# One modulated transformer block with two attention groups and sixteen routed experts

A Trainium2 kernel in raw Bass, and a series of changes to it. Each change is traced through the code, then its result is given.

The kernel computes modulation vectors, normalises and projects five 128-token tiles, runs two groups of attention heads, and adds the gated output projection back to `xr`. The result is normalised and modulated again into `h2T`, router logits are formed per tile, and each of 16 experts takes its top tokens (64 of the sample, 16 of the prompt). Per expert, gpsimd gathers rows by index, the tensor engine multiplies by gate, up and down weights, the scalar engine applies Silu, the vector engine multiplies and weighs, and gpsimd scatters back with an add. The sync engine streams weights through six ring slots plus slots 6 and 7, which hold the gate weights of odd experts. Every engine runs its own program, ordered against the others only by counted semaphores, and the eight banks of `ps` are shared by three engines.

## The inputs

The reference program's inputs, by name, type and shape:

~~~text
x_prompt: float32 [1, 128, 1024]
x_sample: float32 [1, 512, 1024]
cache_a_k: float32 [1, 1, 128, 2, 64]
cache_a_v: float32 [1, 1, 128, 2, 64]
cache_b_k: float32 [1, 1, 128, 2, 64]
cache_b_v: float32 [1, 1, 128, 2, 64]
c: float32 [1, 1024]
c_ctx: float32 [1024]
w_ada: float32 [1, 1024, 6144]
b_ada: float32 [1, 6144]
g_pre_attn: float32 [1, 1024]
w_in: float32 [1, 1024, 1536]
g_qa: float32 [1, 64]
g_ka: float32 [1, 64]
sink_b: float32 [1, 8]
w_out: float32 [1, 1024, 1024]
g_post_attn: float32 [1, 1024]
g_pre_ffn: float32 [1, 1024]
w_router: float32 [1, 1024, 16]
w_gate: float32 [1, 16, 1024, 1024]
w_up: float32 [1, 16, 1024, 1024]
w_down: float32 [1, 16, 1024, 1024]
g_post_ffn: float32 [1, 1024]
~~~

## The kernel

This version passes the check below. Parts that the changes do not touch are left out, as marked.

~~~python
from contextlib import ExitStack
import numpy as np
import concourse.bass as bass
from concourse import mybir
F32 = mybir.dt.float32
I32 = mybir.dt.int32
U32 = mybir.dt.uint32
ALU = mybir.AluOpType
ACT = mybir.ActivationFunctionType
AX = mybir.AxisListType
P = 128
D = 1024
KC = D // P
CTX = 128
LAT = 512
TILES = (CTX + LAT) // P
LT = LAT // P
TOK = CTX + LAT
DH = 64
HEADS = 8
PAIRS = HEADS // 2
E = 16
CAP_L = 2 * LAT // E
CAP_C = 2 * CTX // E
CPAD = 32
HALF = D // 2
QUART = D // 4
N_MOD = 6
EPS = 1e-6
SLOTS = 6
UNIT = 4096
NEG = -1e30
CTX_ROWS = 4 * CTX + 4 * (CPAD - CAP_C)
UNITS = ([("ada", m, h) for m in (0, 1) for h in (0, 1)] + [("win", s, 0) for s in range(3)]
         + [("ada", m, h) for m in (2, 3, 4, 5) for h in (0, 1)] + [("wout", 0, h) for h in (0, 1)])
UNIT_SLOT = [1, 2, 3, 4, 5, 0, 1, 2, 3, 4, 2, 3, 4, 2, 3, 4, 5]
ADA_AFTER = {2: 2, 5: 3, 8: 4, 11: 5}
MODS = (0, 1, 2, 3, 4, 5)
COLS = {0: 0, 1: 1, 3: 2, 4: 3}
OUT_ORDER = [1, 2, 3, 4, 0]
HEAD_UNITS = ([(0, h, t) for t in range(TILES) for h in range(HEADS)]
              + [(1, h, t) for t in OUT_ORDER for h in range(HEADS)])
A_UNITS = TILES * HEADS
OUT_STEPS = {2: (0, 3), 3: (3, 6), 4: (6, 9), 5: (9, 12), 6: (12, 14), 7: (14, 16)}
def slot_of(u):
    return UNIT_SLOT[u]
def unit_before(u, s):
    return max((v for v in range(u) if slot_of(v) == s), default=None)
def key_parts(g, t):
    if t == 0:
        return [(0, TOK, CTX)]
    if g == 0:
        return [(0, 0, 512), (512, 512, TOK - 512)]
    lo, hi = max(0, t - 2), min(LT - 1, t)
    return [(0, 0, CTX), (CTX, CTX + lo * P, (hi + 1 - lo) * P)]
def key_count(g, t):
    return sum(n for _, _, n in key_parts(g, t))
def value_blocks(g, t):
    if t == 0:
        return [4]
    if g == 0:
        return [-1, 0, 1, 2, 3]
    return [-1] + list(range(max(0, t - 2), min(LT - 1, t) + 1))
def build(nc, A, out):
    ctx = ExitStack()
    with ctx:
        def sb(name, n, dt=F32):
            return ctx.enter_context(nc.sbuf_tensor(name, [P, n], dt))
        def sem(name):
            return ctx.enter_context(nc.semaphore(name))
        def dram(name, shape):
            return nc.dram_tensor(name, shape, F32, kind="Internal").ap()
# ... lines 73 to 94 left out
        def ring_slot(s):
            if s >= SLOTS:
                return reg2_qt[:, (s - SLOTS) * UNIT:(s - SLOTS + 1) * UNIT]
            return ring[:, s * UNIT:(s + 1) * UNIT]
# ... lines 99 to 119 left out
        gate_rows = qt[:, 3072:3072 + 2 * D].rearrange("p (c n) -> p c n", c=2)
        cmod = colmod[:, :].rearrange("p (m c k) -> p m c k", m=4, c=2)
        modq = mod[:, :].rearrange("p (m n) -> p m n", m=N_MOD)
        ss1, ms1, rs1 = small[:, 0:5], small[:, 5:10], small[:, 10:15]
        sso, mso, rso = small[:, 15:20], small[:, 20:25], small[:, 25:30]
        ss2, ms2, rs2 = small[:, 30:35], small[:, 35:40], small[:, 40:45]
        ssh, msh, rsh = small[:, 45:53], small[:, 53:61], small[:, 61:69]
        mx, negm, den, rden, esink = (small[:, 69 + 2 * i:71 + 2 * i] for i in range(5))
        lmax, lsum, lrec = small[:, 80:85], small[:, 85:90], small[:, 90:95]
        ssf, msf, rsf = small[:, 95:100], small[:, 100:105], small[:, 105:110]
        logit = kt[:, 0:80].rearrange("p (t e) -> p t e", t=TILES)
        expl = kt[:, 80:160].rearrange("p (t e) -> p t e", t=TILES)
        aff = kt[0:E, 256:256 + TOK]
        vals_l, vals_c = kt[0:E, 1024:1024 + CAP_L], kt[0:E, 1088:1088 + CAP_C]
        idxu_l = kt[0:E, 1104:1104 + CAP_L].bitcast(U32)
        idxu_c = kt[0:E, 1168:1168 + CAP_C].bitcast(U32)
        idxf_l, idxf_c = kt[0:E, 1184:1184 + CAP_L], kt[0:E, 1248:1248 + CAP_C]
        lists = kt[0:E, 1280:1280 + 4 * P].rearrange("e (a r) -> e a r", a=4)
        row_l = kt[:, 1800:1800 + E + 2].bitcast(I32)
        row_c = kt[:, 1820:1820 + E + 2].bitcast(I32)
        g_l, g_c = kt[:, 1840:1840 + E], kt[:, 1856:1856 + E]
        get_l, get_c = kt[:, 1872:1873].bitcast(I32), kt[:, 1873:1874].bitcast(I32)
        put_l, put_c = kt[:, 1874:1875].bitcast(I32), kt[:, 1875:1876].bitcast(I32)
        xg_l, xg_c = reg1[:, 0:512], reg1[:, 512:768]
        xT_l = [v.rearrange("p (j h s) -> p j h s", j=4, h=2) for v in (reg1[:, 768:1280], kt[:, 2048:2560])]
        xT_c = [v.rearrange("p (j q s) -> p j q s", j=2, q=4) for v in (reg1[:, 1280:1536], kt[:, 2560:2816])]
        s_l, s_c = reg1[:, 1536:2048], reg1[:, 2048:2304]
        a_l, a_c = reg1[:, 2304:2816], reg1[:, 2816:3072]
        aT_l = reg1[:, 3072:3584].rearrange("p (j h s) -> p j h s", j=4, h=2)
        aT_c = reg1[:, 3584:3840].rearrange("p (j q s) -> p j q s", j=2, q=4)
        y_l, y_c = reg1[:, 3840:4352], reg1[:, 4352:4608]
        squares = x_in
        zeros = qt[:, 0:QUART]
        rows_l, rows_c = dram("rows_l", [2 * LAT, HALF]), dram("rows_c", [CTX_ROWS, QUART])
        sum_l, sum_c = dram("sum_l", [2 * LAT, HALF]), dram("sum_c", [CTX_ROWS, QUART])
        ps = ctx.enter_context(nc.psum_tensor("ps", [P, 8, 512], F32))
# ... lines 156 to 158 left out
        def scores_at(u):
            return two[u % 2] if u < A_UNITS else ps[:, u % 2, :]
# ... lines 161 to 203 left out
        N_EARLY = 6
        N_CONSTS = 17
        LOADS = [sum((2 if UNITS[v][:2] == ("win", 0) else 1) for v in range(len(UNITS)) if slot_of(v) == s)
# ... lines 207 to 209 left out
        def _(sp):
            sp.dma_start(cvec[:, :], A["c_columns"]).then_inc(cond_in, 16)
            freed = []
            n_half = n_ada = 0
# ... lines 214 to 224 left out
            for u, (kind, m, h) in enumerate(UNITS):
                dst = ring_slot(slot_of(u))
                before = unit_before(u, slot_of(u))
                if before is not None:
                    sp.wait_ge(*freed[before])
                if u == 2:
                    for t in range(TILES):
                        src = A["x_prompt"][0] if t == 0 else A["x_sample"][0, (t - 1) * P:t * P]
                        sp.dma_start(x_in[:, t, :], src).then_inc(x_loaded[t], 16)
                if kind == "ada":
                    src = A["w_ada"][0].rearrange("(p c) n -> p c n", c=KC)[:, 4 * h:4 * h + 4, m * D:(m + 1) * D]
                    sp.dma_start(dst.rearrange("p (c n) -> p c n", c=4), src).then_inc(slot_in[slot_of(u)], 16)
                elif kind == "win":
                    w = A["w_in"][0].rearrange("(c p) n -> p c n", p=P)
                    d = dst.rearrange("p (c n) -> p c n", c=KC)
                    if m == 0:
                        sp.dma_start(d[:, :, 0:256], w[:, :, 512:768]).then_inc(slot_in[slot_of(u)], 16)
                        sp.dma_start(d[:, :, 256:512], w[:, :, 1280:1536]).then_inc(slot_in[slot_of(u)], 16)
                    else:
                        first = 0 if m == 1 else 768
                        sp.dma_start(d, w[:, :, first:first + 512]).then_inc(slot_in[slot_of(u)], 16)
                else:
                    src = A["w_out"][0].rearrange("(c p) n -> p c n", p=P)[:, 4 * h:4 * h + 4, :]
                    sp.dma_start(dst.rearrange("p (c n) -> p c n", c=4), src).then_inc(slot_in[slot_of(u)], 16)
            sp.wait_ge(qkT_ready, 3 * TILES + 1)
            sp.wait_ge(ada_done, N_MOD)
            sp.dma_start(masks, A["window_masks"].rearrange("a p j -> p a j")).then_inc(masks_in, 16)
            for t in range(TILES):
                src = A["x_prompt"][0] if t == 0 else A["x_sample"][0, (t - 1) * P:t * P]
                sp.dma_start(xr[:, t, :], src).then_inc(x_again, 16)
            def expert_weight(e, kind, half, s):
                w = (A["w_gate"], A["w_up"], A["w_down"])[kind]
                src = w[0].rearrange("e (c p) n -> e p c n", p=P)[e][:, 4 * half:4 * half + 4, :]
                sp.dma_start(ring_slot(s).rearrange("p (c n) -> p c n", c=4), src).then_inc(slot_in[s], 16)
            for s in (1, 2, 3, 0, 4, 5):
                sp.wait_ge(*freed[unit_before(len(UNITS), s)])
                if s == 0:
                    sp.wait_ge(pv_done, len(HEAD_UNITS) // 2)
                expert_weight(0, s // 2, s % 2, s)
            sp.wait_ge(scores_done, len(HEAD_UNITS))
            sp.wait_ge(rows_stored, 16 * TILES)
            sp.wait_ge(xn_turned, 2 * TILES)
            for half in (0, 1):
                expert_weight(1, 0, half, SLOTS + half)
            def refill(e, kind, odd=False):
                used = ((gate_a, gate_b), (up_a, up_b), (down_a, down_b))[kind]
                for half in (0, 1):
                    sp.wait_ge(used[half], e - 1 if kind == 0 else e)
                    expert_weight(e, kind, half, SLOTS + half if odd else 2 * kind + half)
            refill(2, 0)
            with sp.Fori(0, E // 2 - 2) as pair:
                for odd in (0, 1):
                    refill(pair * 2 + odd + 1, 1)
                    refill(pair * 2 + odd + 3, 0, odd=not odd)
                    refill(pair * 2 + odd + 1, 2)
            for e in range(E - 3, E):
                refill(e, 1)
                if e + 2 < E:
                    refill(e + 2, 0, odd=True)
                refill(e, 2)
            sp.wait_ge(added_l, 16 * (E + 1))
            sp.wait_ge(added_c, 16 * (E + 1))
            for t in range(TILES):
                src = (sum_c[0:4 * CTX].rearrange("(p q) n -> p (q n)", q=4) if t == 0 else
                       sum_l[2 * (t - 1) * P:2 * t * P].rearrange("(p q) n -> p (q n)", q=2))
                sp.dma_start(total[:, t, :], src).then_inc(sum_in[t], 16)
        @block.tensor
        def _(pe):
            def landed(u):
                loads = sum((2 if UNITS[v][:2] == ("win", 0) else 1) for v in range(u + 1) if slot_of(v) == slot_of(u))
                pe.wait_ge(slot_in[slot_of(u)], 16 * loads)
            def unit_at(u, c):
                return ring_slot(slot_of(u)).rearrange("p (c n) -> p c n", c=c)
            ada_units = [u for u, x in enumerate(UNITS) if x[0] == "ada"]
            win_units = [u for u, x in enumerate(UNITS) if x[0] == "win"]
# ... lines 300 to 313 left out
            def mod_columns(n, m):
                pe.wait_ge(mod_ready, m + 1)
                if n:
                    pe.wait_ge(modcol_ready, n)
                for j in range(2):
                    last = pe.transpose(ps[:, 7, j * P:(j + 1) * P], modq[:, m, j * P:(j + 1) * P], ident[:, :])
                last.then_inc(modcol_done, 1)
# ... lines 321 to 324 left out
            def turn_x(c):
                if c >= 2:
                    pe.wait_ge(ht_ready, c - 1)
                    pe.wait_ge(htc_ready, c - 1)
                for t in range(TILES):
                    if c == 0:
                        pe.wait_ge(x_normed, t + 1)
                    o = ps[:, 5 + c % 2, 0:P] if t == 0 else ps[:, 2 + c % 2, (t - 1) * P:t * P]
                    last = pe.transpose(o, x_in[:, t, c * P:(c + 1) * P], ident[:, :])
                last.then_inc(xt_done, 1)
# ... lines 335 to 387 left out
            def scores(u):
                g, h, t = HEAD_UNITS[u]
                if u == 0:
                    pe.wait_ge(qkT_ready, 3 * TILES + 1)
                if u >= 2:
                    pe.wait_ge(exp_done, u - 1)
                for at, k0, n in key_parts(g, t):
                    last = pe.matmul(scores_at(u)[:, at:at + n], qT[:, 1 - g, h % 4, t * P:(t + 1) * P],
                                     kT[:, g, h // 4, k0:k0 + n], start=True, stop=True)
                last.then_inc(scores_done, 1)
            def turn_probs(u):
                g, h, t = HEAD_UNITS[u]
                pe.wait_ge(probs_ready, u + 1)
                if u == 0:
                    pe.wait_ge(mod_ready, N_MOD)
                if u:
                    pe.wait_ge(pT_ready, u)
                for b in range(key_count(g, t) // P):
                    last = pe.transpose(two[2][:, b * P:(b + 1) * P], probs[:, u % 2, b * P:(b + 1) * P], ident[:, :])
                last.then_inc(probs_turned, 1)
# ... lines 408 to 426 left out
            n_units = len(HEAD_UNITS)
            def cast_gate(n, r):
                cond, half = divmod(r, 2)
                k = 4 * n + r
                if n == 0:
                    bank = 2 + r % 2
                    if r == 0:
                        pe.wait_ge(gate_gained, 1)
                        pe.wait_ge(exp_done, A_UNITS)
                else:
                    bank = 4 + r % 2
                    if r == 0:
                        pe.wait_ge(gate_gained, 2)
                        pe.wait_ge(h2_ready, 2 * TILES)
                if r >= 2:
                    pe.wait_ge(gate_ready, k - 1)
                for q in (0, 1):
                    row = 32 * (2 * half + q) + cond
                    last = pe.matmul(ps[:, bank, q * QUART:(q + 1) * QUART],
                                     ident[:, row:row + 1].to_broadcast([P, P]), modq[:, (2, 5)[n], :],
                                     start=True, stop=True)
                last.then_inc(gate_cast, 1)
# ... lines 449 to 468 left out
            def turn_x1(o, half):
                t, n = OUT_ORDER[o], 2 * o + half
                after = o >= TILES - 2
                pe.wait_ge(xn_ready, o + 1)
                if 0 < n < 2 * TILES - 3:
                    pe.wait_ge(h2_ready, n)
                elif n == 2 * TILES - 3:
                    pe.wait_ge(pT_ready, n_units)
                elif n:
                    pe.wait_ge(h2_ready, n - 1)
                bank = 4 if after and half else 5
                for c in range(4):
                    last = pe.transpose(ps[:, bank, c * P:(c + 1) * P],
                                        xn[:, t, (4 * half + c) * P:(4 * half + c + 1) * P], ident[:, :])
                last.then_inc(xn_turned, 1)
            def route_logits(o):
                t = OUT_ORDER[o]
                pe.wait_ge(h2_ready, 2 * o + 2)
                if o == 0:
                    pe.wait_ge(attn_ready, n_units // 2)
                for c in range(KC):
                    last = pe.matmul(ps[:, 6 if t else 7, t * E:(t + 1) * E], h2T[:, c, t * P:(t + 1) * P],
                                     wr[:, c * E:(c + 1) * E], start=(c == 0), stop=(c == KC - 1))
                last.then_inc(router_done, 1)
            scores(0)
            scores(1)
# ... lines 495 to 508 left out
            project_out(4, 0, KC)
            for o in range(3):
                route_logits(o)
            turn_x1(3, 0)
            project_out(4, KC, KC + 4)
            turn_x1(3, 1)
            project_out(4, KC + 4, 2 * KC)
            route_logits(3)
            pe.wait_ge(aff_ready, 1)
            for t in range(1, TILES):
                last = pe.transpose(ps[0:E, 2, (t - 1) * P:t * P], expl[:, t, :], ident[:, :])
            last.then_inc(aff_turned, 1)
            turn_x1(4, 0)
            turn_x1(4, 1)
            route_logits(4)
            pe.wait_ge(aff_ready, 2)
            pe.transpose(ps[0:E, 3, 0:P], expl[:, 0, :], ident[:, :]).then_inc(aff_turned, 1)
            for r in range(4):
                cast_gate(1, r)
            pe.wait_ge(lists_ready, 1)
            for a in range(4):
                last = pe.transpose(ps[:, 7, a * E:(a + 1) * E], lists[:, a, :], ident[0:E, 0:E])
            last.then_inc(lists_turned, 1)
            G, U, GC, Y, YC, TX, TC, TA = (ps[:, b, :] for b in range(8))
            def turn_rows(n):
                pe.wait_ge(gathered_l, n * 16 + 16)
                pe.wait_ge(gathered_c, n * 16 + 16)
                for j in range(4):
                    pe.transpose(TX[:, j * P:(j + 1) * P], xg_l[:, j * P:(j + 1) * P], ident[:, :])
                for j in range(2):
                    last = pe.transpose(TC[:, j * P:(j + 1) * P], xg_c[:, j * P:(j + 1) * P], ident[:, :])
                last.then_inc(xe_turned, 1)
            def weight_in(s, e):
                pe.wait_ge(slot_in[s], e * 16 + 16 * (LOADS[s] + 1))
            def gate_in(half, pair, odd):
                if odd:
                    pe.wait_ge(slot_in[SLOTS + half], pair * 16 + 16)
                else:
                    pe.wait_ge(slot_in[half], pair * 16 + 16 * (LOADS[half] + 1))
            def product_l(s, o, x):
                w = ring_slot(s).rearrange("p (c n) -> p c n", c=4)
                hf = s % 2
                for j in range(4):
                    for n in (0, 1):
                        last = pe.matmul(o[64 * n:64 * n + 64, :], x[:, j, hf, :], w[:, j, n * HALF:(n + 1) * HALF],
                                         start=(hf == 0 and j == 0), stop=(hf == 1 and j == 3))
                return last
            def product_c(s, o, x):
                w = ring_slot(s).rearrange("p (c n) -> p c n", c=4)
                hf = s % 2
                for j in range(4):
                    c = 4 * hf + j
                    for q in range(4):
                        last = pe.matmul(o[32 * q:32 * q + 32, :], x[:, c % 2, c // 2, :],
                                         w[:, j, q * QUART:(q + 1) * QUART], start=(c == 0), stop=(c == KC - 1))
                return last
            pe.wait_ge(rows_ready, 1)
            pe.wait_ge(gate_ready, 8)
            turn_rows(0)
            def gate_product(pair, odd, half):
                gate_in(half, pair, odd)
                s = SLOTS * odd + half
                product_c(s, GC[:, 0:QUART], xT_c[odd])
                product_l(s, G, xT_l[odd]).then_inc((gate_a, gate_b)[half], 1)
            def expert(e, odd, following):
                weight_in(2, e)
                pe.wait_ge(silu_done, e * 2 + 2)
                product_c(2, GC[:, QUART:], xT_c[odd])
                product_l(2, U, xT_l[odd]).then_inc(up_a, 1)
                turn_rows(e + 1)
                weight_in(3, e)
                product_c(3, GC[:, QUART:], xT_c[odd]).then_inc(up_c, 1)
                product_l(3, U, xT_l[odd]).then_inc(up_b, 1)
                pe.wait_ge(act_c_ready, e + 1)
                if following:
                    pe.wait_ge(xe_ready, e + 2)
                    gate_product(*following, 0)
                for j in range(2):
                    last = pe.transpose(TC[:, QUART + j * P:QUART + (j + 1) * P], a_c[:, j * P:(j + 1) * P],
                                        ident[:, :])
                last.then_inc(act_c_turned, 1)
                pe.wait_ge(act_l_ready, e + 1)
                for j in range(4):
                    last = pe.transpose(TA[:, j * P:(j + 1) * P], a_l[:, j * P:(j + 1) * P], ident[:, :])
                last.then_inc(act_l_turned, 1)
                if following:
                    gate_product(*following, 1)
                pe.wait_ge(y_ready, e + 1)
                weight_in(4, e)
                pe.wait_ge(actT_c_ready, e + 1)
                product_c(4, YC[:, 0:QUART], aT_c)
                pe.wait_ge(actT_l_ready, e + 1)
                product_l(4, Y, aT_l).then_inc(down_a, 1)
                weight_in(5, e)
                product_c(5, YC[:, 0:QUART], aT_c)
                product_l(5, Y, aT_l).then_inc(down_b, 1)
            pe.wait_ge(xe_ready, 1)
            gate_product(0, 0, 0)
# ... lines 607 to 613 left out
        def _(act):
            n_loads = [0]
            def load(dst, src, **how):
                act.dma_start(dst, src, **how).then_inc(consts_in, 16)
                n_loads[0] += 1
# ... lines 619 to 640 left out
            act.wait_ge(silu_cleared, 1)
            act.activation(silu[:, :, 0:2], cvec[:, :].rearrange("p (c k) -> p k c", c=2), ACT.Silu).then_inc(silu_ready, 1)
            for t in range(TILES):
                act.wait_ge(x_loaded[t], 16)
                act.activation(xn[:, t, :], x_in[:, t, :], ACT.Square, accum_out=ss1[:, t:t + 1]).then_inc(x_squared, 1)
            for t in range(TILES):
                act.wait_ge(x_rstd, t + 1)
                act.activation(x_in[:, t, :], x_in[:, t, :], ACT.Identity, scale=rs1[:, t:t + 1]).then_inc(x_normed, 1)
            act.wait_ge(modcol_ready, 2)
            for c in range(KC):
                act.wait_ge(xt_done, c + 1)
                act.activation(hT[:, c, 0:P], ps[:, 5 + c % 2, 0:P], ACT.Identity, bias=cmod[:, 0, 0, c:c + 1],
                               scale=cmod[:, 1, 0, c:c + 1]).then_inc(htc_ready, 1)
            for i in range(3 * TILES):
                s, t = divmod(i, TILES)
# ... lines 656 to 672 left out
            def exponentials(u):
                g, h, t = HEAD_UNITS[u]
                n = key_count(g, t)
                b = u % 2
                act.wait_ge(negmax_ready, u + 1)
                if u >= 2:
                    act.wait_ge(probs_turned, u - 1)
                if g:
                    act.activation(esink[:, b:b + 1], sink[:, h:h + 1], ACT.Exp, bias=negm[:, b:b + 1]).then_inc(sink_exp, 1)
                act.activation(probs[:, b, 0:n], scores_at(u)[:, 0:n], ACT.Exp, bias=negm[:, b:b + 1],
                               scale=DH ** -0.5, accum_out=den[:, b:b + 1]).then_inc(exp_done, 1)
            def copy_gate(n, r):
                cond, half = divmod(r, 2)
                act.wait_ge(gate_cast, 4 * n + r + 1)
                bank = (4 + r % 2) if n else (2 + r % 2)
                act.activation(gate_rows[:, cond, half * HALF:(half + 1) * HALF], ps[:, bank, :],
                               ACT.Copy).then_inc(gate_ready, 1)
            def square_out(o):
                t = OUT_ORDER[o]
                act.wait_ge(wout_done, o + 1)
                act.activation(xn[:, t, :].rearrange("p (a n) -> p a n", a=2), out_lat if t else out_ctx, ACT.Square,
                               accum_out=sso[:, t:t + 1]).then_inc(o_squared, 1)
            def square_x1(o):
                t = OUT_ORDER[o]
                act.wait_ge(x1_ready, o + 1)
                act.activation(xn[:, t, :], xr[:, t, :], ACT.Square, accum_out=ss2[:, t:t + 1]).then_inc(x1_squared, 1)
            def normalise_x1(o):
                t = OUT_ORDER[o]
                act.wait_ge(x1_rstd, o + 1)
                act.activation(xn[:, t, :], xr[:, t, :], ACT.Identity, scale=rs2[:, t:t + 1]).then_inc(xn_ready, 1)
            def store_rows(o):
                t = OUT_ORDER[o]
                act.wait_ge(xn_ready, o + 1)
                if t == 0:
                    act.dma_start(rows_c[0:4 * CTX].rearrange("(p q) n -> p (q n)", q=4), xn[:, 0, :]).then_inc(rows_stored, 16)
                else:
                    act.dma_start(rows_l[2 * (t - 1) * P:2 * t * P].rearrange("(p q) n -> p (q n)", q=2),
                                  xn[:, t, :]).then_inc(rows_stored, 16)
            exponentials(0)
            for u in range(n_units):
# ... lines 713 to 719 left out
                k = u // 2
                if k >= 2:
                    act.wait_ge(pv_done, k - 1)
                n = key_count(g, t)
                act.activation(pT[:, k % 2, u % 2, 0:n], two[2][:, 0:n], ACT.Copy).then_inc(pT_ready, 1)
                if o == 0 and j < 4:
                    copy_gate(0, j)
            for step in (square_out, square_x1, normalise_x1, store_rows):
                step(3)
            square_out(4)
            act.wait_ge(logits_ready, 1)
            act.activation(expl[:, 1:, :], logit[:, 1:, :], ACT.Exp).then_inc(logits_exp, 1)
            square_x1(4)
            normalise_x1(4)
            store_rows(4)
            for half in (0, 1):
                act.wait_ge(xn_turned, 2 * TILES - 1 + half)
                for c in range(4):
                    k = 4 * half + c
                    last = act.activation(h2T[:, k, 0:P], ps[:, 5 - half, c * P:(c + 1) * P], ACT.Identity,
                                          bias=cmod[:, 2, 0, k:k + 1], scale=cmod[:, 3, 0, k:k + 1])
                last.then_inc(h2_ready, 1)
            act.wait_ge(logits_ready, 2)
            act.activation(expl[:, 0, :], logit[:, 0, :], ACT.Exp).then_inc(logits_exp, 1)
            for r in range(4):
                copy_gate(1, r)
            def silu_gate(e):
                act.wait_ge(gate_b, e + 1)
                act.activation(s_c, ps[:, 2, 0:QUART], ACT.Silu).then_inc(silu_done, 1)
                act.activation(s_l, ps[:, 0, :], ACT.Silu).then_inc(silu_done, 1)
            def copy_turned(e):
                act.wait_ge(act_c_turned, e + 1)
                act.activation(aT_c.rearrange("p j q s -> p (j q s)"), ps[:, 6, QUART:], ACT.Copy).then_inc(actT_c_ready, 1)
                act.wait_ge(act_l_turned, e + 1)
                act.activation(aT_l.rearrange("p j h s -> p (j h s)"), ps[:, 7, :], ACT.Copy).then_inc(actT_l_ready, 1)
            silu_gate(0)
            with act.Fori(0, E - 1) as e:
                copy_turned(e)
                silu_gate(e + 1)
            copy_turned(E - 1)
            for t in range(TILES):
                act.wait_ge(sum_in[t], 16)
                act.activation(squares[:, t, :], total[:, t, :], ACT.Square,
                               accum_out=ssf[:, t:t + 1]).then_inc(f_squared, 1)
            for t in range(TILES):
# ... lines 765 to 769 left out
        def _(dve):
            chain = [0]
            def link(ins):
                ins.then_inc(dve_step, 1)
                chain[0] += 1
                dve.wait_ge(dve_step, chain[0])
# ... lines 776 to 782 left out
            def columns(m):
                n = COLS[m]
                dve.wait_ge(modcol_done, n + 1)
                for cond in (0, 1):
                    dst = cmod[:, n, cond, :].rearrange("p (q j) -> p q j", j=2)
                    if n % 2 == 0:
                        last = dve.tensor_copy(dst, cols[:, :, :, cond])
                    else:
                        g = gpre[:, (n // 2) * KC:(n // 2 + 1) * KC].rearrange("p (q j) -> p q j", j=2)
                        last = dve.scalar_tensor_tensor(dst, cols[:, :, :, cond], 1.0, g, ALU.add, ALU.mult)
                last.then_inc(modcol_ready, 1)
# ... lines 794 to 829 left out
            def paired(x3):
                return x3.rearrange("p (s j) d -> p j s d", s=2)
            def same(x3):
                return x3
# ... lines 834 to 929 left out
            def attn_out(k):
                g, h, t = HEAD_UNITS[2 * k]
                dve.wait_ge(pv_done, k + 1)
                dve.tensor_copy(attnT[:, 4 * g + h // 2, t * P:(t + 1) * P],
                                ps[:, 6 + k % 2, 0:P]).then_inc(attn_ready, 1)
            def out_mean(o):
                t = OUT_ORDER[o]
                dve.wait_ge(o_squared, o + 1)
                dve.tensor_scalar(mso[:, t:t + 1], sso[:, t:t + 1], 1.0 / D, EPS, ALU.mult, ALU.add).then_inc(o_mean, 1)
            def gate_out(o):
                t = OUT_ORDER[o]
                dve.wait_ge(o_rstd, o + 1)
                if o == 0:
                    dve.wait_ge(gate_ready, 4)
                dve.scalar_tensor_tensor(xn[:, t, :].rearrange("p (a n) -> p a n", a=2), out_lat if t else out_ctx,
                                         rso[:, t:t + 1],
                                         gate_rows[:, min(t, 1), :].rearrange("p (a n) -> p a n", a=2),
                                         ALU.mult, ALU.mult).then_inc(o_scaled, 1)
            def add_out(o):
                t = OUT_ORDER[o]
                if o == 0:
                    dve.wait_ge(x_again, 16 * TILES)
                dve.wait_ge(o_scaled, o + 1)
                dve.tensor_tensor(xr[:, t, :], xr[:, t, :], xn[:, t, :], ALU.add).then_inc(x1_ready, 1)
            def x1_mean_of(o):
                t = OUT_ORDER[o]
                dve.wait_ge(x1_squared, o + 1)
                dve.tensor_scalar(ms2[:, t:t + 1], ss2[:, t:t + 1], 1.0 / D, EPS, ALU.mult, ALU.add).then_inc(x1_mean, 1)
            def modulate_x1(o, half):
                t = OUT_ORDER[o]
                cond, tt = min(t, 1), slice(t * P, (t + 1) * P)
                dve.wait_ge(xn_turned, 2 * o + half + 1)
                bank = 4 if o >= TILES - 2 and half else 5
                v = ps[:, bank, :].rearrange("p (c n) -> p c n", c=4)
                scale, shift = (cmod[:, m, cond, 4 * half:4 * half + 4].unsqueeze(2).to_broadcast([P, 4, P]) for m in (3, 2))
                link(dve.tensor_tensor(v, v, scale, ALU.mult))
                dve.tensor_tensor(h2T[:, 4 * half:4 * half + 4, tt], v, shift, ALU.add).then_inc(h2_ready, 1)
            maxima(0)
            for u in range(n_units):
# ... lines 969 to 1000 left out
            modulate_x1(3, 1)
            def softmax(n, tiles, bank):
                k = tiles.stop - tiles.start
                lg = ps[:, bank, tiles.start * E:tiles.stop * E].rearrange("p (t e) -> p t e", t=k)
                wide = lambda v: v[:, tiles].unsqueeze(2).to_broadcast([P, k, E])
                link(dve.tensor_reduce(lmax[:, tiles], lg, AX.X, ALU.max))
                dve.tensor_tensor(logit[:, tiles, :], lg, wide(lmax), ALU.subtract).then_inc(logits_ready, 1)
                dve.wait_ge(logits_exp, n)
                link(dve.tensor_reduce(lsum[:, tiles], expl[:, tiles, :], AX.X, ALU.add))
                link(dve.reciprocal(lrec[:, tiles], lsum[:, tiles]))
                dve.tensor_tensor(expl[:, tiles, :], expl[:, tiles, :], wide(lrec), ALU.mult).then_inc(aff_ready, 1)
            def top_eight(vals, idx, part, r, cap):
                k = slice(8 * r, 8 * r + 8)
                link(dve.max(vals[:, k], part))
                link(dve.max_index(idx[:, k], vals[:, k], part))
                if 8 * r + 8 < cap:
                    link(dve.match_replace(part, vals[:, k], part, -1.0))
            dve.wait_ge(router_done, TILES - 1)
            softmax(1, slice(1, TILES), 6)
            dve.wait_ge(aff_turned, 1)
            link(dve.tensor_copy(aff[:, CTX:], ps[0:E, 2, :]))
            def context_softmax():
                dve.wait_ge(router_done, TILES)
                softmax(2, slice(0, 1), 7)
            among = {0: (lambda: gate_out(4), lambda: add_out(4)), 1: (lambda: x1_mean_of(4),), 5: (context_softmax,)}
            out_mean(4)
            for r in range(CAP_L // 8):
                top_eight(vals_l, idxu_l, aff[:, CTX:], r, CAP_L)
                for step in among.get(r, ()):
                    step()
            dve.wait_ge(aff_turned, 2)
            link(dve.tensor_copy(aff[:, 0:CTX], ps[0:E, 3, 0:CTX]))
            for r in range(CAP_C // 8):
                top_eight(vals_c, idxu_c, aff[:, 0:CTX], r, CAP_C)
            link(dve.tensor_copy(idxf_l, idxu_l))
            link(dve.tensor_copy(idxf_c, idxu_c))
            dve.wait_ge(pad_set, 3)
            for h in (0, 1):
                o = h * CAP_L
                dve.tensor_scalar(lists[:, 0, o:o + CAP_L], idxf_l, 2.0, float(h), ALU.mult, ALU.add)
                dve.tensor_copy(lists[:, 1, o:o + CAP_L], vals_l)
            for q in range(4):
                o = q * CPAD
                dve.tensor_scalar(lists[:, 2, o:o + CAP_C], idxf_c, 4.0, float(q), ALU.mult, ALU.add)
                last = dve.tensor_copy(lists[:, 3, o:o + CAP_C], vals_c)
            last.then_inc(lists_ready, 1)
            dve.wait_ge(lists_turned, 1)
            turned = ps[:, 7, 0:4 * E].rearrange("p (a e) -> p a e", a=4)
            dve.tensor_copy(row_l[:, 0:E], turned[:, 0, :])
            dve.tensor_copy(g_l, turned[:, 1, :]).then_inc(y_ready, 1)
            dve.tensor_copy(row_c[:, 0:E], turned[:, 2, :])
            dve.tensor_copy(g_c, turned[:, 3, :]).then_inc(rows_ready, 1)
            def modulate(n, odd):
                dve.wait_ge(xe_turned, n + 1)
                tx = ps[:, 5, :].rearrange("p (j h s) -> p j h s", j=4, h=2)
                tc = ps[:, 6, 0:QUART].rearrange("p (j q s) -> p j q s", j=2, q=4)
# ... lines 1057 to 1060 left out
                dve.tensor_tensor(xT_l[odd], tx, by_l[1], ALU.mult)
                dve.tensor_tensor(xT_c[odd], tc, by_c[1], ALU.mult).then_inc(xe_scaled, 1)
                dve.wait_ge(xe_scaled, n + 1)
                dve.tensor_tensor(xT_l[odd], xT_l[odd], by_l[0], ALU.add)
                dve.tensor_tensor(xT_c[odd], xT_c[odd], by_c[0], ALU.add).then_inc(xe_ready, 1)
            def activations(e):
                dve.wait_ge(up_c, e + 1)
                dve.wait_ge(silu_done, e * 2 + 2)
                dve.tensor_tensor(a_c, s_c, ps[:, 2, QUART:], ALU.mult).then_inc(act_c_ready, 1)
                dve.wait_ge(up_b, e + 1)
                dve.tensor_tensor(a_l, s_l, ps[:, 1, :], ALU.mult).then_inc(act_l_ready, 1)
            def weigh(e):
                dve.wait_ge(down_b, e + 1)
                dve.wait_ge(added_l, e * 16 + 16)
                dve.wait_ge(added_c, e * 16 + 16)
                dve.tensor_scalar(y_l, ps[:, 3, :], g_l[:, bass.ds(e, 1)], None, ALU.mult)
                dve.tensor_scalar(y_c, ps[:, 4, 0:QUART], g_c[:, bass.ds(e, 1)], None, ALU.mult).then_inc(y_ready, 1)
# ... lines 1078 to 1083 left out
            def last_gated(t):
                dve.wait_ge(f_squared, t + 1)
                dve.tensor_scalar(msf[:, t:t + 1], ssf[:, t:t + 1], 1.0 / D, EPS, ALU.mult, ALU.add).then_inc(f_mean, 1)
                dve.tensor_tensor(total[:, t, :], total[:, t, :], gate_rows[:, min(t, 1), :], ALU.mult).then_inc(f_gated, 1)
            def last_sum(t):
                dve.wait_ge(f_rstd, t + 1)
                dve.wait_ge(f_gated, t + 1)
                dve.scalar_tensor_tensor(total[:, t, :], total[:, t, :], rsf[:, t:t + 1], xr[:, t, :],
                                         ALU.mult, ALU.add).then_inc(f_ready, 1)
# ... lines 1093 to 1098 left out
        def _(pool):
            pool.memset(zeros, 0.0).then_inc(zeros_set, 1)
            pool.memset(kt[:, :], 0.0).then_inc(kt_cleared, 1)
            pool.wait_ge(mhalf_set, 1)
            def root(dst, mean, n, ready, done, count):
                pool.wait_ge(ready, count)
                pool.tensor_tensor(dst, mean, mhalf[:, 0:n], ALU.pow).then_inc(done, 1)
# ... lines 1106 to 1121 left out
            pool.iota(lists[:, 2, :].rearrange("e (q r) -> e q r", q=4)[:, :, CAP_C:], [[CPAD - CAP_C, 4], [1, CPAD - CAP_C]],
                      base=4 * CTX, channel_multiplier=0, allow_small_or_imprecise_dtypes=True).then_inc(pad_set, 1)
            pool.memset(lists[:, 3, :].rearrange("e (q r) -> e q r", q=4)[:, :, CAP_C:], 0.0).then_inc(pad_set, 1)
            pool.memset(kt[:, 1800:1840].bitcast(I32), 0).then_inc(pad_set, 1)
            def hold(pool):
                pool.tensor_tensor(held, mhalf[:, 0:1], mhalf[:, 1:2], ALU.add).then_inc(held_ops, 1)
            def gather(n):
                pool.tensor_copy(get_l, row_l[:, bass.ds(n, 1)])
                pool.tensor_copy(get_c, row_c[:, bass.ds(n, 1)]).then_inc(get_copied, 1)
                pool.wait_ge(get_copied, n + 1)
                hold(pool)
                pool.indirect_dma_start(xg_l, None, rows_l, bass.IndirectOffsetOnAxis(ap=get_l, axis=0))\
                    .then_inc(gathered_l, 16)
                pool.indirect_dma_start(xg_c, None, rows_c, bass.IndirectOffsetOnAxis(ap=get_c, axis=0))\
                    .then_inc(gathered_c, 16)
            pool.wait_ge(rows_ready, 1)
            pool.wait_ge(rows_stored, 16 * TILES)
            pool.wait_ge(pad_cleared, 16)
            gather(0)
            pool.wait_ge(xe_turned, 1)
            gather(1)
            with pool.Fori(0, E) as e:
                pool.wait_ge(xe_turned, e + 2)
                gather(e + 2)
                pool.wait_ge(added_l, e * 16 + 16)
                pool.wait_ge(added_c, e * 16 + 16)
                pool.tensor_copy(put_l, row_l[:, bass.ds(e, 1)])
                pool.tensor_copy(put_c, row_c[:, bass.ds(e, 1)]).then_inc(put_copied, 1)
                pool.wait_ge(put_copied, e + 1)
                pool.wait_ge(y_ready, e + 2)
                hold(pool)
                pool.indirect_dma_start(sum_l, bass.IndirectOffsetOnAxis(ap=put_l, axis=0), y_l, None,
                                        compute_op=ALU.add).then_inc(added_l, 16)
                pool.indirect_dma_start(sum_c, bass.IndirectOffsetOnAxis(ap=put_c, axis=0), y_c, None,
                                        compute_op=ALU.add).then_inc(added_c, 16)
            pool.wait_ge(added_l, 16 * (E + 1))
            pool.wait_ge(added_c, 16 * (E + 1))
            for t in range(TILES):
                root(rsf[:, t:t + 1], msf[:, t:t + 1], 1, f_mean, f_rstd, t + 1)
_INS = ["x_prompt", "x_sample", "cache_a_k", "cache_a_v", "cache_b_k", "cache_b_v", "w_ada", "b_ada",
        "w_in", "g_qa", "g_ka", "sink_b", "w_out", "g_post_attn", "w_router", "w_gate",
        "w_up", "w_down", "g_post_ffn"]
_OUTS = [(1, CTX, D), (1, LAT, D)] + [(1, 1, CTX, 2, DH)] * 4
GRID_W = 64
ROPE_THETA = 10000.0
# ... lines 1167 to 1182 left out
def column_layouts(inputs):
    c = [np.asarray(inputs["c_ctx"]).reshape(P, KC), np.asarray(inputs["c"]).reshape(P, KC)]
    g = [np.asarray(inputs[n]).reshape(KC, P).T for n in ("g_pre_attn", "g_pre_ffn")]
    return {"c_columns": np.ascontiguousarray(np.concatenate(c, axis=1)),
            "g_pre_columns": np.ascontiguousarray(np.concatenate(g, axis=1))}
def kernel(**inputs):
# ... lines 1189 to 1193 left out
    for name, a in {**given, **column_layouts(inputs), **shape_constants()}.items():
        arrays[f"in_{name}"] = a
        handles[name] = nc.dram_tensor(f"in_{name}", a.shape, mybir.dt.from_np(a.dtype), kind="ExternalInput").ap()
    outs = [nc.dram_tensor(f"out_{i}", s, F32, kind="ExternalOutput").ap() for i, s in enumerate(_OUTS)]
# ... lines 1198 to 1201 left out
~~~

## The check

Each version is built for the chip and then run in the instruction-level simulator with its race detector on. The run must end, and the outputs must be finite and agree with the reference within bounds. A version can fail by a data race (a PSUM bank conflict among them), a semaphore race, a deadlock, NaN or inf, wrong values, a read of memory that it has not written, or a refusal by the build. The simulator fills memory that was never written with NaN and refuses most reads of bytes that still belong to an earlier tile.

## Change 1, to the kernel above

~~~diff
--- before.py
+++ after.py
@@ -135,8 +135,8 @@
         idxu_c = kt[0:E, 1168:1168 + CAP_C].bitcast(U32)
         idxf_l, idxf_c = kt[0:E, 1184:1184 + CAP_L], kt[0:E, 1248:1248 + CAP_C]
         lists = kt[0:E, 1280:1280 + 4 * P].rearrange("e (a r) -> e a r", a=4)
-        row_l = kt[:, 1800:1800 + E + 2].bitcast(I32)
-        row_c = kt[:, 1820:1820 + E + 2].bitcast(I32)
+        row_l = kt[:, 1800:1800 + E + 1].bitcast(I32)
+        row_c = kt[:, 1820:1820 + E + 1].bitcast(I32)
         g_l, g_c = kt[:, 1840:1840 + E], kt[:, 1856:1856 + E]
         get_l, get_c = kt[:, 1872:1873].bitcast(I32), kt[:, 1873:1874].bitcast(I32)
         put_l, put_c = kt[:, 1874:1875].bitcast(I32), kt[:, 1875:1876].bitcast(I32)
@@ -521,10 +521,10 @@
             turn_x1(4, 0)
             turn_x1(4, 1)
             route_logits(4)
+            for r in range(4):
+                cast_gate(1, r)
             pe.wait_ge(aff_ready, 2)
             pe.transpose(ps[0:E, 3, 0:P], expl[:, 0, :], ident[:, :]).then_inc(aff_turned, 1)
-            for r in range(4):
-                cast_gate(1, r)
             pe.wait_ge(lists_ready, 1)
             for a in range(4):
                 last = pe.transpose(ps[:, 7, a * E:(a + 1) * E], lists[:, a, :], ident[0:E, 0:E])
@@ -732,13 +732,6 @@
             square_x1(4)
             normalise_x1(4)
             store_rows(4)
-            for half in (0, 1):
-                act.wait_ge(xn_turned, 2 * TILES - 1 + half)
-                for c in range(4):
-                    k = 4 * half + c
-                    last = act.activation(h2T[:, k, 0:P], ps[:, 5 - half, c * P:(c + 1) * P], ACT.Identity,
-                                          bias=cmod[:, 2, 0, k:k + 1], scale=cmod[:, 3, 0, k:k + 1])
-                last.then_inc(h2_ready, 1)
             act.wait_ge(logits_ready, 2)
             act.activation(expl[:, 0, :], logit[:, 0, :], ACT.Exp).then_inc(logits_exp, 1)
             for r in range(4):
@@ -1019,15 +1012,14 @@
             softmax(1, slice(1, TILES), 6)
             dve.wait_ge(aff_turned, 1)
             link(dve.tensor_copy(aff[:, CTX:], ps[0:E, 2, :]))
-            def context_softmax():
-                dve.wait_ge(router_done, TILES)
-                softmax(2, slice(0, 1), 7)
-            among = {0: (lambda: gate_out(4), lambda: add_out(4)), 1: (lambda: x1_mean_of(4),), 5: (context_softmax,)}
-            out_mean(4)
+            among = {0: lambda: out_mean(4), 1: lambda: gate_out(4), 2: lambda: add_out(4), 3: lambda: x1_mean_of(4),
+                     5: lambda: (modulate_x1(4, 0), modulate_x1(4, 1))}
             for r in range(CAP_L // 8):
                 top_eight(vals_l, idxu_l, aff[:, CTX:], r, CAP_L)
-                for step in among.get(r, ()):
-                    step()
+                if r in among:
+                    among[r]()
+            dve.wait_ge(router_done, TILES)
+            softmax(2, slice(0, 1), 7)
             dve.wait_ge(aff_turned, 2)
             link(dve.tensor_copy(aff[:, 0:CTX], ps[0:E, 3, 0:CTX]))
             for r in range(CAP_C // 8):
@@ -1138,11 +1130,9 @@
             pool.wait_ge(rows_stored, 16 * TILES)
             pool.wait_ge(pad_cleared, 16)
             gather(0)
-            pool.wait_ge(xe_turned, 1)
-            gather(1)
             with pool.Fori(0, E) as e:
-                pool.wait_ge(xe_turned, e + 2)
-                gather(e + 2)
+                pool.wait_ge(xe_turned, e + 1)
+                gather(e + 1)
                 pool.wait_ge(added_l, e * 16 + 16)
                 pool.wait_ge(added_c, e * 16 + 16)
                 pool.tensor_copy(put_l, row_l[:, bass.ds(e, 1)])
~~~

The change moves the context tile's modulation from the scalar engine to `modulate_x1(4, ...)` in `among`, moves its softmax after the loop, puts `cast_gate(1, r)` before the `aff_ready` wait, and has `gather` run one expert ahead. Two things are to be checked: whether every wait in `cast_gate(1, r)` can be met before `aff_turned` reaches 2, and whether `gather(e + 1)` stays within `row_l` and feeds every `turn_rows`.

`cast_gate(1, r)` waits for `gate_gained` at 2, for `h2_ready` at `2 * TILES`, which is 10, and for r = 2 and 3 for `gate_ready` at 5 and 6. `modulate_x1(3, 1)` is the eighth half; `modulate_x1(4, 0)` and `modulate_x1(4, 1)`, at step 5, make 10. `gate_ready` 5 and 6 come from `copy_gate(1, 0)` and `copy_gate(1, 1)`, behind `act.wait_ge(logits_ready, 2)`. `softmax(2, slice(0, 1), 7)` raises that once `router_done` is 5, and `route_logits(4)` precedes `cast_gate`. Between its `aff_turned` wait at 2 and its `lists_turned` wait, whose transposes follow `cast_gate` in both versions, the vector engine runs only the `aff` copy, top-eight rounds, index copies and lists, which feed none of these waits.

`row_l` has E + 1 = 17 columns, and e runs 0 to 15, so `gather(e + 1)` reads columns 1 to 16. Column 16 holds the 0 of the `kt[:, 1800:1840]` memset, a valid row. With `gather(0)` there are 17 gathers, 272 counts, exactly what `turn_rows(16)` needs. Each gather in the loop waits for `xe_turned` at e + 1, when `xg_l` has been read. Scatter e - 1, ahead of it, needs `y_ready` at e + 1 and so the down products of `expert(e - 1)`, which need no gather beyond e.

Verdict: it passes the check.

Result: the version passed the check.

## Change 2, to the kernel above

~~~diff
--- before.py
+++ after.py
@@ -572,7 +572,6 @@
                 product_l(s, G, xT_l[odd]).then_inc((gate_a, gate_b)[half], 1)
             def expert(e, odd, following):
                 weight_in(2, e)
-                pe.wait_ge(silu_done, e * 2 + 2)
                 product_c(2, GC[:, QUART:], xT_c[odd])
                 product_l(2, U, xT_l[odd]).then_inc(up_a, 1)
                 turn_rows(e + 1)
~~~

The change removes the tensor engine's wait on `silu_done` at the start of `expert`, before the first up products. Two things are to be checked: whether the writes to `GC[:, QUART:]` remain ordered after `silu_gate` reads `ps[:, 2, 0:QUART]` in the same bank, and whether `activations` of the preceding expert has read `U` and `GC[:, QUART:]` before they are overwritten.

`silu_gate(e)` starts when `gate_b` reaches e + 1, an increment carried by the last matmul of `gate_product` for half 1. Its first activation reads `ps[:, 2, 0:QUART]` on all 128 partitions, and `silu_done` is raised when it finishes. On the tensor engine the next expert body opens with `weight_in(2, e)`, a wait on a weight DMA alone. `product_c(2, GC[:, QUART:], xT_c[odd])` follows and writes columns 256 to 511 of bank 2, in all four quadrants. Both streams are released by the same gate products, and no semaphore leads from the Silu read to these matmuls.

For the preceding expert, `activations(e - 1)` reads `ps[:, 2, QUART:]` and `ps[:, 1, :]` and raises `act_c_ready` and `act_l_ready` to e. The tensor engine waits for both counts inside `expert(e - 1)`, so that overwrite is ordered.

The Silu read is not. The columns are disjoint, but the Trainium skill's page "PSUM — Partial Sum Buffer" makes any two engines on one bank and quadrant collide. Expert 0 already has a data race on bank 2.

Verdict: it fails with a data race.

Result: the version failed with a data race.

~~~text
PsumBankConflict: PSUM bank conflict (core 0): Activation READ(ps) and the earlier PE WRITE(ps) both use PSUM bank 2, partitions 0-31, and nothing orders them: the earlier instruction is PE instruction #1380 and engine Activation is only synchronized with PE instructions through #1371. Two engines may not access one 2048-byte PSUM bank within the same 32-partition quadrant at the same time, reads included and whether or not their bytes overlap (here partitions 0-31 on PE and 0-127 on Activation): the bank is one single-ported RAM per partition and the hardware does not arbitrate. On trn2 the NEFF runs to completion and NRT reports TRAINIUM_NC_ERROR_TYPE_PSUM_COLLISION (NRT_EXEC_COMPLETED_WITH_ERR, code 1004), a colliding read can return corrupted data and a colliding Activation or DVE write is mostly dropped; measured for every pairing of a PE write, an Activation read or write and a DVE read or write in one block, clean across quadrants and across banks. Order the two with a semaphore wait, or put them on different banks. (neuron-cc's scheduler fences such pairs, in a pass concourse does not run; Tile serializes the accesses to each PSUM bank.)
[cut]
~~~

## Change 3, on top of change 1

~~~diff
--- before.py
+++ after.py
@@ -266,22 +266,21 @@
             sp.wait_ge(xn_turned, 2 * TILES)
             for half in (0, 1):
                 expert_weight(1, 0, half, SLOTS + half)
-            def refill(e, kind, odd=False):
-                used = ((gate_a, gate_b), (up_a, up_b), (down_a, down_b))[kind]
-                for half in (0, 1):
-                    sp.wait_ge(used[half], e - 1 if kind == 0 else e)
-                    expert_weight(e, kind, half, SLOTS + half if odd else 2 * kind + half)
-            refill(2, 0)
-            with sp.Fori(0, E // 2 - 2) as pair:
-                for odd in (0, 1):
-                    refill(pair * 2 + odd + 1, 1)
-                    refill(pair * 2 + odd + 3, 0, odd=not odd)
-                    refill(pair * 2 + odd + 1, 2)
-            for e in range(E - 3, E):
-                refill(e, 1)
-                if e + 2 < E:
-                    refill(e + 2, 0, odd=True)
-                refill(e, 2)
+            def expert_loads(e, odd, last=False):
+                for half, used in ((0, up_a), (1, up_b)):
+                    sp.wait_ge(used, e)
+                    expert_weight(e, 1, half, 2 + half)
+                if not last:
+                    for half, used in ((0, gate_a), (1, gate_b)):
+                        sp.wait_ge(used, e)
+                        expert_weight(e + 1, 0, half, half if odd else SLOTS + half)
+                for half, used in ((0, down_a), (1, down_b)):
+                    sp.wait_ge(used, e)
+                    expert_weight(e, 2, half, 4 + half)
+            with sp.Fori(0, E // 2 - 1) as pair:
+                expert_loads(pair * 2 + 1, True)
+                expert_loads(pair * 2 + 2, False)
+            expert_loads(E - 1, True, last=True)
             sp.wait_ge(added_l, 16 * (E + 1))
             sp.wait_ge(added_c, 16 * (E + 1))
             for t in range(TILES):
@@ -521,10 +520,10 @@
             turn_x1(4, 0)
             turn_x1(4, 1)
             route_logits(4)
+            pe.wait_ge(aff_ready, 2)
+            pe.transpose(ps[0:E, 3, 0:P], expl[:, 0, :], ident[:, :]).then_inc(aff_turned, 1)
             for r in range(4):
                 cast_gate(1, r)
-            pe.wait_ge(aff_ready, 2)
-            pe.transpose(ps[0:E, 3, 0:P], expl[:, 0, :], ident[:, :]).then_inc(aff_turned, 1)
             pe.wait_ge(lists_ready, 1)
             for a in range(4):
                 last = pe.transpose(ps[:, 7, a * E:(a + 1) * E], lists[:, a, :], ident[0:E, 0:E])
@@ -1012,14 +1011,15 @@
             softmax(1, slice(1, TILES), 6)
             dve.wait_ge(aff_turned, 1)
             link(dve.tensor_copy(aff[:, CTX:], ps[0:E, 2, :]))
-            among = {0: lambda: out_mean(4), 1: lambda: gate_out(4), 2: lambda: add_out(4), 3: lambda: x1_mean_of(4),
-                     5: lambda: (modulate_x1(4, 0), modulate_x1(4, 1))}
+            def context_softmax():
+                dve.wait_ge(router_done, TILES)
+                softmax(2, slice(0, 1), 7)
+            among = {0: (lambda: gate_out(4), lambda: add_out(4)), 1: (lambda: x1_mean_of(4),), 5: (context_softmax,)}
+            out_mean(4)
             for r in range(CAP_L // 8):
                 top_eight(vals_l, idxu_l, aff[:, CTX:], r, CAP_L)
-                if r in among:
-                    among[r]()
-            dve.wait_ge(router_done, TILES)
-            softmax(2, slice(0, 1), 7)
+                for step in among.get(r, ()):
+                    step()
             dve.wait_ge(aff_turned, 2)
             link(dve.tensor_copy(aff[:, 0:CTX], ps[0:E, 3, 0:CTX]))
             for r in range(CAP_C // 8):
~~~

The change replaces `refill` with `expert_loads`, puts `cast_gate(1, r)` back after the `aff_turned` transpose, and gives `among` a new table with `context_softmax` and without `modulate_x1(4, ...)`. Two things are to be checked: whether each load in `expert_loads` waits for the last product that read its slot, and whether some engine still writes the context tile of `h2T` and brings `h2_ready` to `2 * TILES`.

In `expert_loads(e, ...)` the up loads wait for `up_a` and `up_b` at e, which `product_l(2, ...)` and `product_l(3, ...)` of expert e - 1 reach, after the `product_c` on the same slot. Gate weights of expert e + 1 share slots with expert e - 1, whose gate products bring `gate_a` and `gate_b` to e. The down slots wait for `down_a` and `down_b` at e, again expert e - 1. Every load follows the last reader of its slot.

`modulate_x1(3, 1)` is the eighth half on the vector engine, so `h2_ready` is 8. The new `among` holds `gate_out(4)`, `add_out(4)`, `x1_mean_of(4)` and `context_softmax`. The scalar engine goes from `store_rows(4)` straight to `act.wait_ge(logits_ready, 2)`.

The tensor engine passes `turn_x1(4, 1)`, which needs 8, then stops in `route_logits(4)`, which needs 2 * 4 + 2 = 10. `router_done` stays at 4. At step 5 `context_softmax` waits for 5, so `logits_ready` stays at 1 and the scalar engine waits for 2. Nothing remains to raise `h2_ready`: the kernel deadlocks.

Verdict: it deadlocks.

Result: the version deadlocked.

~~~text
DeadlockException: Deadlock detected!
simulate(): machine quiescent with 57 timeline(s) still parked — deadlock:
  core 0 I-1961: parked on DeviceAcquire { device: Engine { engine: PE, component: WAIT_STAGE }, role: OTHER, parts: DeviceParts { mask: 65535, mode: 0 } }
  core 0 I-1961: parked on SemWait { wait: SyncWait { sync_type: semaphore, id: 167, ant_name: Some("h2_ready"), wait_mode: sem_ge_imm, wait_value: Some(10), wait_reg: None }, receive_overhead_ns: 29 }
  core 0 I-1962: parked on DeviceAcquire { device: Engine { engine: PE, component: WAIT_STAGE }, role: OTHER, parts: DeviceParts { mask: 65535, mode: 0 } }
  core 0 I-1963: parked on DeviceAcquire { device: Engine { engine: PE, component: WAIT_STAGE }, role: OTHER, parts: DeviceParts { mask: 65535, mode: 0 } }
[cut]
~~~

## Change 4, on top of change 1

~~~diff
--- before.py
+++ after.py
@@ -266,22 +266,21 @@
             sp.wait_ge(xn_turned, 2 * TILES)
             for half in (0, 1):
                 expert_weight(1, 0, half, SLOTS + half)
-            def refill(e, kind, odd=False):
-                used = ((gate_a, gate_b), (up_a, up_b), (down_a, down_b))[kind]
-                for half in (0, 1):
-                    sp.wait_ge(used[half], e - 1 if kind == 0 else e)
-                    expert_weight(e, kind, half, SLOTS + half if odd else 2 * kind + half)
-            refill(2, 0)
-            with sp.Fori(0, E // 2 - 2) as pair:
-                for odd in (0, 1):
-                    refill(pair * 2 + odd + 1, 1)
-                    refill(pair * 2 + odd + 3, 0, odd=not odd)
-                    refill(pair * 2 + odd + 1, 2)
-            for e in range(E - 3, E):
-                refill(e, 1)
-                if e + 2 < E:
-                    refill(e + 2, 0, odd=True)
-                refill(e, 2)
+            def expert_loads(e, odd, last=False):
+                for half, used in ((0, up_a), (1, up_b)):
+                    sp.wait_ge(used, e)
+                    expert_weight(e, 1, half, 2 + half)
+                if not last:
+                    for half, used in ((0, gate_a), (1, gate_b)):
+                        sp.wait_ge(used, e)
+                        expert_weight(e + 1, 0, half, half if odd else SLOTS + half)
+                for half, used in ((0, down_a), (1, down_b)):
+                    sp.wait_ge(used, e)
+                    expert_weight(e, 2, half, 4 + half)
+            with sp.Fori(0, E // 2 - 1) as pair:
+                expert_loads(pair * 2 + 1, True)
+                expert_loads(pair * 2 + 2, False)
+            expert_loads(E - 1, True, last=True)
             sp.wait_ge(added_l, 16 * (E + 1))
             sp.wait_ge(added_c, 16 * (E + 1))
             for t in range(TILES):
@@ -1012,14 +1011,15 @@
             softmax(1, slice(1, TILES), 6)
             dve.wait_ge(aff_turned, 1)
             link(dve.tensor_copy(aff[:, CTX:], ps[0:E, 2, :]))
-            among = {0: lambda: out_mean(4), 1: lambda: gate_out(4), 2: lambda: add_out(4), 3: lambda: x1_mean_of(4),
-                     5: lambda: (modulate_x1(4, 0), modulate_x1(4, 1))}
+            def context_softmax():
+                dve.wait_ge(router_done, TILES)
+                softmax(2, slice(0, 1), 7)
+            among = {0: (lambda: gate_out(4), lambda: add_out(4)), 1: (lambda: x1_mean_of(4),), 5: (context_softmax,)}
+            out_mean(4)
             for r in range(CAP_L // 8):
                 top_eight(vals_l, idxu_l, aff[:, CTX:], r, CAP_L)
-                if r in among:
-                    among[r]()
-            dve.wait_ge(router_done, TILES)
-            softmax(2, slice(0, 1), 7)
+                for step in among.get(r, ()):
+                    step()
             dve.wait_ge(aff_turned, 2)
             link(dve.tensor_copy(aff[:, 0:CTX], ps[0:E, 3, 0:CTX]))
             for r in range(CAP_C // 8):
~~~

The change replaces `refill` with `expert_loads` and gives `among` a table that runs `context_softmax` at step 5 and no longer holds `modulate_x1(4, ...)`. Two things are to be checked: whether `h2_ready` still reaches the `2 * TILES` that `route_logits(4)` and `cast_gate(1, 0)` wait for, and whether `expert_loads` puts each expert's gate weights in the slots that `gate_in` waits on.

`route_logits(4)` waits for `h2_ready` at 10, and `cast_gate(1, 0)`, behind it, for the same 10. In the version it starts from, counts 9 and 10 came from `modulate_x1(4, 0)` and `modulate_x1(4, 1)` at step 5. Step 5 now holds `context_softmax`, and the scalar engine's code between `store_rows(4)` and `act.wait_ge(logits_ready, 2)` is empty. `modulate_x1(3, 1)` leaves the count at 8.

The tensor engine gets through `turn_x1(4, 0)` and `turn_x1(4, 1)`, which need 7 and 8, and parks in `route_logits(4)` with `router_done` at 4. `context_softmax` parks the vector engine on `router_done` at 5. The scalar engine parks on `logits_ready` at 2, which only the `softmax` behind that wait gives. Nothing left raises `h2_ready`, so all three stay parked.

In `expert_loads`, odd e sends the gate weights of the even expert e + 1 to slots 0 and 1, and even e sends those of an odd expert to slots 6 and 7. `gate_in` waits on just those slots, one load per pair. That half is sound, but the deadlock comes before the first expert.

Verdict: it deadlocks.

Result: the version deadlocked.

~~~text
DeadlockException: Deadlock detected!
simulate(): machine quiescent with 55 timeline(s) still parked — deadlock:
  core 0 I-1961: parked on DeviceAcquire { device: Engine { engine: PE, component: WAIT_STAGE }, role: OTHER, parts: DeviceParts { mask: 65535, mode: 0 } }
  core 0 I-1961: parked on SemWait { wait: SyncWait { sync_type: semaphore, id: 167, ant_name: Some("h2_ready"), wait_mode: sem_ge_imm, wait_value: Some(10), wait_reg: None }, receive_overhead_ns: 29 }
  core 0 I-1962: parked on DeviceAcquire { device: Engine { engine: PE, component: WAIT_STAGE }, role: OTHER, parts: DeviceParts { mask: 65535, mode: 0 } }
  core 0 I-1963: parked on DeviceAcquire { device: Engine { engine: PE, component: WAIT_STAGE }, role: OTHER, parts: DeviceParts { mask: 65535, mode: 0 } }
[cut]
~~~

## Change 5, to the kernel above

~~~diff
--- before.py
+++ after.py
@@ -266,22 +266,21 @@
             sp.wait_ge(xn_turned, 2 * TILES)
             for half in (0, 1):
                 expert_weight(1, 0, half, SLOTS + half)
-            def refill(e, kind, odd=False):
-                used = ((gate_a, gate_b), (up_a, up_b), (down_a, down_b))[kind]
-                for half in (0, 1):
-                    sp.wait_ge(used[half], e - 1 if kind == 0 else e)
-                    expert_weight(e, kind, half, SLOTS + half if odd else 2 * kind + half)
-            refill(2, 0)
-            with sp.Fori(0, E // 2 - 2) as pair:
-                for odd in (0, 1):
-                    refill(pair * 2 + odd + 1, 1)
-                    refill(pair * 2 + odd + 3, 0, odd=not odd)
-                    refill(pair * 2 + odd + 1, 2)
-            for e in range(E - 3, E):
-                refill(e, 1)
-                if e + 2 < E:
-                    refill(e + 2, 0, odd=True)
-                refill(e, 2)
+            def expert_loads(e, odd, last=False):
+                if not last:
+                    for half, used in ((0, gate_a), (1, gate_b)):
+                        sp.wait_ge(used, e)
+                        expert_weight(e + 1, 0, half, half if odd else SLOTS + half)
+                for half, used in ((0, up_a), (1, up_b)):
+                    sp.wait_ge(used, e)
+                    expert_weight(e, 1, half, 2 + half)
+                for half, used in ((0, down_a), (1, down_b)):
+                    sp.wait_ge(used, e)
+                    expert_weight(e, 2, half, 4 + half)
+            with sp.Fori(0, E // 2 - 1) as pair:
+                expert_loads(pair * 2 + 1, True)
+                expert_loads(pair * 2 + 2, False)
+            expert_loads(E - 1, True, last=True)
             sp.wait_ge(added_l, 16 * (E + 1))
             sp.wait_ge(added_c, 16 * (E + 1))
             for t in range(TILES):
~~~

The change replaces `refill` and its loops with `expert_loads`, which loads the next expert's gate weights, then this expert's up and down weights. Two things are to be checked: whether the `gate_a` and `gate_b` waits at count `e` cover the last read of the slot that expert `e + 1` overwrites, and whether the load order lets every `weight_in` and `gate_in` wait be met without a cycle.

The gate weights of expert e + 1 go to slots 0 and 1 when e is odd and to slots 6 and 7 when e is even. Those slots last served expert e - 1, of the same parity. `gate_product` runs `product_c` and then `product_l` on a slot, and the last matmul of `product_l` raises `gate_a` or `gate_b`; expert e - 1 brings the count to e. The Trainium skill's page "TensorE: Matmul & The Clock Gate" has matmuls complete in program order, so count e covers every read of the slot.

All waits in `expert_loads(e, ...)` are at e: gate, up and down products of expert e - 1. To finish that body, the tensor engine needs up and down weights e - 1 and gate weights e, all issued by `expert_loads(e - 1, ...)`. Expert 0's six loads and expert 1's gate loads stand before the loop, so each call needs only its predecessor and no cycle forms.

Seven pairs give e = 1 to 14, the final call gives 15, and gate loads end with expert 15. Each slot therefore receives the count that `weight_in` or `gate_in` expects.

Verdict: it passes the check.

Result: the version passed the check.

## Change 6, on top of change 1

~~~diff
--- before.py
+++ after.py
@@ -135,8 +135,8 @@
         idxu_c = kt[0:E, 1168:1168 + CAP_C].bitcast(U32)
         idxf_l, idxf_c = kt[0:E, 1184:1184 + CAP_L], kt[0:E, 1248:1248 + CAP_C]
         lists = kt[0:E, 1280:1280 + 4 * P].rearrange("e (a r) -> e a r", a=4)
-        row_l = kt[:, 1800:1800 + E + 1].bitcast(I32)
-        row_c = kt[:, 1820:1820 + E + 1].bitcast(I32)
+        row_l = kt[:, 1800:1800 + E + 2].bitcast(I32)
+        row_c = kt[:, 1820:1820 + E + 2].bitcast(I32)
         g_l, g_c = kt[:, 1840:1840 + E], kt[:, 1856:1856 + E]
         get_l, get_c = kt[:, 1872:1873].bitcast(I32), kt[:, 1873:1874].bitcast(I32)
         put_l, put_c = kt[:, 1874:1875].bitcast(I32), kt[:, 1875:1876].bitcast(I32)
@@ -1130,9 +1130,11 @@
             pool.wait_ge(rows_stored, 16 * TILES)
             pool.wait_ge(pad_cleared, 16)
             gather(0)
+            pool.wait_ge(xe_turned, 1)
+            gather(1)
             with pool.Fori(0, E) as e:
-                pool.wait_ge(xe_turned, e + 1)
-                gather(e + 1)
+                pool.wait_ge(xe_turned, e + 2)
+                gather(e + 2)
                 pool.wait_ge(added_l, e * 16 + 16)
                 pool.wait_ge(added_c, e * 16 + 16)
                 pool.tensor_copy(put_l, row_l[:, bass.ds(e, 1)])
~~~

The change widens `row_l` and `row_c` to `E + 2` columns and issues `gather(1)` before the pool loop, so that the loop gathers two experts ahead. Two things are to be checked: whether the columns read by `gather(E + 1)` hold written, valid row indices, and whether `xe_turned` reaches `e + 2` without needing the scatter that follows it in the same pool iteration.

`gather(e + 2)` with e up to 15 reads column 17 of `row_l` and `row_c`, which are `kt` columns 1817 and 1837. The views now span 1800 to 1817 and 1820 to 1837 and do not overlap. `pool.memset(kt[:, 1800:1840].bitcast(I32), 0)` writes all of them; the vector engine waits for `pad_set` at 3, then fills columns 0 to 15 and raises `rows_ready`, for which gpsimd waits. Columns 16 and 17 keep index 0, a row present in `rows_l` (1024 rows) and `rows_c` (576 rows).

`xe_turned` reaches e + 2 through `turn_rows(e + 1)`, which stands in `expert(e)` before its down products. It needs `gather(e + 1)`, issued one iteration earlier, or before the loop when e is 0. The preceding body, `expert(e - 1)`, waits for `y_ready` at e, from `weigh(e - 2)`, which needs `added_l` at 16 * (e - 1). Scatter e - 3 supplies that count, so scatter e is not needed.

The 18 gathers cover the 17 calls of `turn_rows`; `gather(17)` lands in `xg_l` after `turn_rows(16)` has read it.

Verdict: it passes the check.

Result: the version passed the check.
